# A change to a kernel

A Trainium2 kernel in Tile for eight cores. Each change is traced through the code before it is run; then its result is given, and at the end why.

## The inputs

From the reference program:

~~~python
D_MODEL = 1024
BATCH = 1
SEQ = 2048
DEPTH = 1
CHUNK = 64
HEAD_DIM = 64
EPS = 1e-6
SWA_Q_HEADS = 8
SWA_KV_HEADS = 2
SWA_GROUP = SWA_Q_HEADS // SWA_KV_HEADS
WINDOW = 128
WINDOW_CHUNKS = WINDOW // CHUNK
SB_HEADS = 8
SB_BLOCK = 128
NUM_BUCKETS = 32
MAX_DISTANCE = 128
N_GROUPS = 4
EXPERTS_PER_GROUP = 8
N_EXPERTS = N_GROUPS * EXPERTS_PER_GROUP
TOP_K = 2
D_EXPERT = 512
ROW_BLOCK = 128
A_Q_WIDTH = SWA_Q_HEADS * HEAD_DIM
A_KV_WIDTH = SWA_KV_HEADS * HEAD_DIM
B_WIDTH = SB_HEADS * HEAD_DIM
N_BRANCH = 2
IN_WIDTHS = [A_Q_WIDTH, A_KV_WIDTH, A_KV_WIDTH, B_WIDTH, B_WIDTH, B_WIDTH, N_BRANCH * D_MODEL]
IN_WIDTH = sum(IN_WIDTHS)
IN_SPLITS = [int(v) for v in np.cumsum(IN_WIDTHS)[:-1]]
kernel_name = "hybrid_swa_stickbreak_hmoe_block"
_drawn_inputs = setup_float32
def setup_float32(seed: int = 0) -> dict:
    key = jax.random.key(0)
    ks = jax.random.split(key, 20)
    f32 = jnp.float32
    nrm = lambda k, shape, scale: jax.random.normal(k, shape, f32) * scale
    return {
        "x": nrm(ks[0], (BATCH, SEQ, D_MODEL), 1.0),
        "norm_mix_g": 1.0 + nrm(ks[1], (DEPTH, D_MODEL), 0.02),
        "w_in": nrm(ks[2], (DEPTH, D_MODEL, IN_WIDTH), D_MODEL ** -0.5),
        "b_gate": nrm(ks[3], (DEPTH, N_BRANCH * D_MODEL), 0.02),
        "qa_norm_g": 1.0 + nrm(ks[4], (DEPTH, HEAD_DIM), 0.02),
        "ka_norm_g": 1.0 + nrm(ks[5], (DEPTH, HEAD_DIM), 0.02),
        "sinks": nrm(ks[6], (DEPTH, SWA_Q_HEADS), 0.5),
        "rel_bias_table": nrm(ks[7], (NUM_BUCKETS, SWA_Q_HEADS), 0.1),
        "w_proj_a": nrm(ks[8], (DEPTH, A_Q_WIDTH, D_MODEL), A_Q_WIDTH ** -0.5),
        "w_proj_b": nrm(ks[9], (DEPTH, B_WIDTH, D_MODEL), B_WIDTH ** -0.5),
        "w_out": nrm(ks[10], (DEPTH, D_MODEL, D_MODEL), D_MODEL ** -0.5),
        "norm_ffn_g": 1.0 + nrm(ks[11], (DEPTH, D_MODEL), 0.02),
        "w_group": nrm(ks[12], (DEPTH, D_MODEL, N_GROUPS), D_MODEL ** -0.5),
        "b_group": nrm(ks[13], (DEPTH, N_GROUPS), 0.01),
        "w_router": nrm(ks[14], (DEPTH, D_MODEL, N_EXPERTS), D_MODEL ** -0.5),
        "b_router": nrm(ks[15], (DEPTH, N_GROUPS, EXPERTS_PER_GROUP), 0.01),
        "w1": nrm(ks[16], (DEPTH, N_EXPERTS, D_MODEL, D_EXPERT), D_MODEL ** -0.5),
        "w3": nrm(ks[17], (DEPTH, N_EXPERTS, D_MODEL, D_EXPERT), D_MODEL ** -0.5),
        "w2": nrm(ks[18], (DEPTH, N_EXPERTS, D_EXPERT, D_MODEL), D_EXPERT ** -0.5),
    }
def setup_float32(seed=0):
    import zlib
    import numpy as np
    out = dict(_drawn_inputs(seed))
    spreads = {}
    factors = {'b_gate': 5.142,
     'qa_norm_g': 8.0,
     'ka_norm_g': 7.195,
     'sinks': 8.0,
     'rel_bias_table': 3.117,
     'b_group': 14.067,
     'b_router': 4.218}
    for name, (base, spread) in spreads.items():
        noise = np.random.default_rng([zlib.crc32(name.encode()), seed]).standard_normal(out[name].shape)
        drawn = base * np.exp(spread * noise) if base else spread * noise
        out[name] = __import__('jax').numpy.asarray(drawn.astype(out[name].dtype))
    for name, factor in factors.items():
        out[name] = (out[name] * factor).astype(out[name].dtype)
    return out
def setup_inputs():
    return {k: jnp.asarray(v).astype(jnp.bfloat16) for k, v in setup_float32(0).items()}
~~~

## The kernel

This version passes the check below. Parts that the changes do not touch are left out, as marked.

~~~python
import math
import ml_dtypes
import numpy as np
import concourse.bass as bass
import concourse.tile as tile
from concourse import mybir
from concourse.kernels.custom_comms.operand import get_peer_info
from concourse.libnrt import ArmIdentity
BF = mybir.dt.bfloat16
F32 = mybir.dt.float32
F32R = mybir.dt.float32r
ACT = mybir.ActivationFunctionType
ALU = mybir.AluOpType
AX = mybir.AxisListType
GROUPS = [list(range(8))]
CAP = 32
PHYS = {ArmIdentity(k, n=128).logical: k for k in range(128)}
NEG = -30000.0
EPS = 1e-6
def input_shard_spec() -> dict[str, tuple]:
    eight = ("core_a", "core_b", "hbm")
    return {
        "rel_bias_table": (None, eight),
        "sinks": (None, eight),
    }
def _bucket_onehot():
    rel = np.arange(320) - 191
    n = np.abs(rel)
    nf = np.maximum(n, 1).astype(np.float32)
    large = 8 + (np.log(nf / np.float32(8)) / np.float32(math.log(16.0)) * np.float32(8)).astype(np.int32)
    large = np.minimum(large, 15)
    b = np.where(rel > 0, 16, 0) + np.where(n < 8, n, large)
    return (np.arange(32)[:, None] == b[None, :]).astype(np.float32)
def _consts():
# ... lines 35 to 46 left out
    iota = np.tile(np.arange(32, dtype=np.float32), (128, 1))
# ... lines 48 to 53 left out
    arr = np.concatenate([ident, negtri, negm, tris, ones, band, band0, iota, strip, lom, (i + j == 127), np.tile(np.arange(1, 17), (128, 1)), 2.0 * ident], axis=1)
# ... lines 55 to 63 left out
def kernel(tc: tile.TileContext, ins: dict, outs: list) -> None:
# ... lines 65 to 71 left out
    bscr = nc.dram_tensor("bscr", [1, 320], BF)
    V = nc.vector
    with (
        tc.sbuf_pool(name="const", bufs=1) as cp,
        tc.sbuf_pool(name="slab", bufs=1) as sl,
        tc.psum_pool(name="big", bufs=3) as pb,
        tc.psum_pool(name="acc", bufs=2) as pa,
    ):
        ET = mybir.EngineType
        order = tc.manual_schedule(engines={ET.PE, ET.Activation, ET.Pool, ET.SP, ET.DVE})
        order.__enter__()
        def big():
            return pb.tile([128, 1024], F32, tag="big", name="big")
        def acc():
            return pa.tile([128, 512], F32, tag="acc", name="acc")
        def accb():
            return pa.tile([128, 1024], BF, tag="acc", name="accb")
        def tmp(tag, shape, dt, bufs=1):
            return sl.tile(shape, dt, name=tag, tag=tag, bufs=bufs)
        pid = nc.sync.partition_id()
        pid_a = nc.scalar.partition_id()
        x_own = cp.tile([128, 2, 1024], BF, name="x_own")
        xv = ins["x"][0, :, :].rearrange("(c o i) d -> c o i d", c=4, o=8)
        for c in range(4):
            eng, pp = (nc.sync, pid) if c % 2 == 0 else (nc.scalar, pid_a)
            eng.dma_start(
                out=x_own[(c % 2) * 64:(c % 2) * 64 + 64, c // 2, :],
                in_=xv[c, bass.ds(pp, 1), :, :].rearrange("o i d -> (o i) d"),
            )
        NCON = carr.shape[1]
        con = cp.tile([128, NCON], BF, name="con")
        nc.gpsimd.dma_start(out=con[:, 0:128], in_=ctab[:, 0:128])
        gT = cp.tile([128, 8], BF, name="gT")
# ... lines 105 to 117 left out
        wch = sl.tile([128, 4096], BF, name="wch", tag="F2")[:, 0:3072].rearrange("p (k n) -> p k n", k=8)
        wct = sl.tile([128, 4096], BF, name="wc", tag="F1")
        wc = wct[:, 0:2560].rearrange("p (k n) -> p k n", k=8)
        wkr = wct[:, 2560:3584].rearrange("p (k n) -> p k n", k=8)
        wkb = sl.tile([128, 4096], BF, name="wkb", tag="C1")
# ... lines 123 to 126 left out
        kqb = sl.tile([128, 4096], BF, name="kqb", tag="K")
        kbx = kqb[:, 0:2048]
        qbx = kqb[:, 2048:4096]
        def load_wc(n):
            nc.sync.dma_start(out=wc[:, :, n * 64:(n + 1) * 64], in_=wv[:, :, bass.ds(offs[n], 64)])
        def hold(ap):
            V.memset(ap, 0.0)
# ... lines 134 to 139 left out
        hs = cp.tile([128, 1], BF, name="hs")
        gqk = cp.tile([128, 2], BF, name="gqk")
        mhalf = cp.tile([128, 8], F32, name="mhalf")
        V.memset(mhalf[:], -0.5)
        warm = cp.tile([128, 1], F32, name="warm")
        nc.scalar.activation(warm[:], mhalf[:, 0:1], ACT.Square)
        def rstd_of(dst, ss, n, nf=1):
            V.tensor_scalar(dst, ss, 1.0 / n, EPS, ALU.mult, ALU.add)
            nc.gpsimd.tensor_tensor(dst, dst, mhalf[:, 0:nf], ALU.pow)
        identf = cp.tile([128, 128], F32, name="identf")
        V.tensor_copy(identf[:], ident)
        xT = cp.tile([128, 2, 8, 128], BF, name="xT", tag="h2")
        rbo = cp.tile([128, 4, 64], F32, name="rbo")
        rs2 = cp.tile([128, 2], F32, name="rs2")
        onesf = cp.tile([128, 128], F32, name="onesf")
        V.memset(onesf[:], 1.0)
        o64 = cp.tile([64, 1], F32, name="o64")
        V.memset(o64[:], 1.0 / 64)
        gTf = cp.tile([128, 8], F32, name="gTf")
# ... lines 159 to 169 left out
        def own_rstd():
# ... lines 171 to 175 left out
            nc.gpsimd.tensor_tensor(rs2[:], rs2[:], mhalf[:, 0:2], ALU.pow)
            ps = acc()
            for j in range(2):
                dg = tmp("dg", [128, 128], F32, 2)
# ... lines 180 to 182 left out
        h01 = sl.tile([128, 2, 8, 512], BF, name="h01", tag="B01")
        h23 = sl.tile([128, 2, 8, 512], BF, name="h23", tag="B23")
        hall = [h01[:, 0], h01[:, 1], h23[:, 0], h23[:, 1]]
        rba = sl.tile([64, 4, 512], F32, name="rba", tag="F0")
        def mid_loads():
            nc.gpsimd.dma_start(out=kbx[64:128, 512:2048], in_=stab[:, 512:2048])
            nc.gpsimd.dma_start(out=wkr, in_=wv[:, :, 512:640])
            nc.gpsimd.dma_start(out=con[:, 384:1056], in_=ctab[:, 384:1056])
            nc.gpsimd.dma_start(out=con[:, 1120:NCON], in_=ctab[:, 1120:NCON])
            nc.gpsimd.memset(qbx[64:128, :], 0.0)
        with tc.collective(replica_groups=GROUPS, shared_outs=[h01[:], h23[:], rba[:]], sems=5) as cc:
            for c in (0, 4, 1, 2, 3):
                if c < 4:
# ... lines 196 to 202 left out
                    if c == 1:
                        mid_loads()
                else:
                    inc = cc.remote_dma_broadcast_einops(
                        rba[:], rbo[0:64],
# ... lines 208 to 213 left out
        tbl = cp.tile([32, 1], BF, name="tbl")
        nc.sync.dma_start(out=tbl[:], in_=ins["rel_bias_table"][:, :])
        ohs = cp.tile([32, 320], BF, name="ohs")
        nc.sync.dma_start(out=ohs[:], in_=otab[:, :])
        snk = cp.tile([128, 1], BF, name="snk")
        nc.sync.dma_start(out=snk[:], in_=ins["sinks"][:, :].to_broadcast([128, 1]))
        bg = cp.tile([128, 16], BF, name="bg")
        rb = cp.tile([128, 36], BF, name="rb")
        wr = cp.tile([128, 8, 36], BF, name="wr")
        def late_loads():
            nc.sync.dma_start(out=bg[:], in_=ins["b_gate"][0:1, :].rearrange("o (t p) -> p (o t)", p=128))
            nc.sync.dma_start(out=rb[:, 0:4], in_=ins["b_group"][0:1, :].to_broadcast([128, 4]))
            nc.sync.dma_start(out=rb[:, 4:36], in_=ins["b_router"][0:1, :, :].rearrange("o g e -> o (g e)").to_broadcast([128, 32]))
            nc.sync.dma_start(out=wr[:, :, 0:4], in_=ins["w_group"][0, :, :].rearrange("(k p) n -> p k n", p=128))
            nc.sync.dma_start(out=wr[:, :, 4:36], in_=ins["w_router"][0, :, :].rearrange("(k p) n -> p k n", p=128))
        wqf = sl.tile([128, 8, 64], F32, name="wqf", tag="qk")
        gTb = gTf[:].unsqueeze(2).to_broadcast([128, 8, 128])
        V.tensor_tensor(wch[:, :, 256:384], wc[:, :, 0:128], gTb, ALU.mult)
        for k in range(8):
            nc.scalar.activation(wqf[:, k, :], wc[:, k, 128:192], ACT.Copy, scale=gTf[:, k:k + 1])
        V.tensor_copy(wch[:, :, 0:64], wqf[:])
        V.tensor_tensor(wch[:, :, 192:256], wqf[:], wch[:, :, 0:64], ALU.subtract)
        for k in range(8):
            nc.scalar.activation(
                wch[:, k, 64:192].rearrange("p (v h l) -> p v h l", v=2, h=4),
                wc[:, k, 192:320].rearrange("p (v l h) -> p v h l", v=2, h=4), ACT.Copy, scale=gTf[:, k:k + 1])
        wkf = wkb[:, 2048:4096].bitcast(F32).rearrange("p (k n) -> p k n", k=8)
        def own_kw():
            nc.gpsimd.tensor_tensor(wkf, wkr, gTb, ALU.mult)
        def own_kw2():
            V.tensor_copy(wkh[:, :, 0:128], wkf)
            V.tensor_tensor(wkh[:, :, 128:256], wkf, wkh[:, :, 0:128], ALU.subtract)
        gq8 = cp.tile([128, 2], F32, name="gq8")
        snkf = cp.tile([128, 1], F32, name="snkf")
        lom = cp.tile([128, 1], F32, name="lom")
        def small_consts():
            V.tensor_copy(gq8[:, 1:2], gqk[:, 1:2])
            V.scalar_tensor_tensor(gq8[:, 0:1], gqk[:, 0:1], 0.125, hs[:], ALU.mult, ALU.mult)
            V.tensor_copy(snkf[:], snk[:])
        bias = cp.tile([128, 192], F32, name="bias")
        bias0 = cp.tile([128, 192], F32, name="bias0")
        brow = cp.tile([1, 320], BF, name="brow", tag="brow")
        brev = cp.tile([128, 192], BF, name="brev", tag="brow2")
        def bias_row():
            psb = acc()
            nc.tensor.matmul(psb[0:1, 0:320], tbl[:], ohs[:], start=True, stop=True)
            V.tensor_copy(brow[:], psb[0:1, 0:320])
            nc.sync.dma_start(out=bscr[:, :], in_=brow[:])
            nc.sync.dma_start(out=brev[:], in_=bass.AP(bscr, 0, [[1, 128], [1, 192]]))
        def bias_tile():
            psb2 = acc()
            nc.tensor.matmul(psb2[:, 0:192], flip, brev[:], start=True, stop=True)
            V.tensor_tensor(bias0[:], psb2[:, 0:192], band0, ALU.add)
            V.tensor_tensor(bias[:], psb2[:, 0:192], band, ALU.add)
        vvh = sl.tile([128, 4096], BF, name="vvh", tag="VH")
        vv = vvh[:, 0:2048].rearrange("p (t n) -> p t n", t=16)
        hT = vvh[:, 2048:4096].rearrange("p (c k i) -> p c k i", c=4, k=8)
        def own_h(ks):
            for k in ks:
                V.scalar_tensor_tensor(
                    hT[:, :, k, :].rearrange("p (j c) i -> p j c i", j=2),
                    xT[:, :, k, :].rearrange("p j (c i) -> p j c i", c=2), gTf[:, k:k + 1],
                    rbo[:].rearrange("p (j c) i -> p j c i", j=2), ALU.mult, ALU.mult)
        qaT = sl.tile([128, 2048], F32, name="qaT", tag="Q0")
        kaT = sl.tile([128, 2112], F32, name="kaT", tag="Q1")
        V.memset(kaT[:, 0:64], 0.0)
        s01 = sl.tile([128, 4608], BF, name="s01", tag="S01")
        s2t = sl.tile([128, 5376], BF, name="s2t", tag="S2")
        sp = [s01[:, 0:1280], s01[:, 1280:4608], s2t[:], None]
        DIAG = {0: 0, 1: 512, 3: 896, 2: 1024}
        last = [None]
        psAs = {}
        def sp_block(c, j):
            dd = j - 4 * c
            if dd < 0:
                return sp[c][:, j * 512:(j + 1) * 512], 0
            o = c * 2048 + DIAG[dd]
            return sp[c][:, o:o + 512 - 128 * dd], 128 * dd
        def qkv_b(c):
            cs = slice(c * 512, (c + 1) * 512)
            psB = acc()
            for k in range(8):
                nc.tensor.matmul(psB[:], wch[:, k, 256:384], hall[c][:, k, :], start=(k == 0), stop=(k == 7))
            V.scalar_tensor_tensor(qbx[0:64, cs], psB[0:64, :], 0.125, rba[:, c, :], ALU.mult, ALU.mult)
            V.tensor_tensor(kbx[0:64, cs], psB[64:128, :], rba[:, c, :], ALU.mult)
        def qkv_a(c, q):
            if q == 0:
                psAs[c] = big()
            psA = psAs[c]
            for k in range(8):
                nc.tensor.matmul(
                    psA[:, q * 256:(q + 1) * 256], hall[c][:, k, q * 128:(q + 1) * 128], wch[:, k, 0:256],
                    start=(k == 0), stop=(k == 7),
                )
        qks = {}
        r16 = cp.tile([128, 16], F32, name="r16")
        def qkv_norm(c):
            psA = psAs[c]
            if c == 0:
                psr4 = acc()
                for q in range(16):
                    nc.tensor.matmul(psr4[:, q:q + 1], rba[:, q // 4, (q % 4) * 128:(q % 4 + 1) * 128], o64[:], start=True, stop=True)
                V.tensor_copy(r16[:], psr4[:, 0:16])
            r4 = r16[:, 4 * c:4 * c + 4]
            psAv = psA[:].rearrange("p (q n) -> p q n", q=4)
            V.tensor_tensor(vv[:, 4 * c:4 * c + 4, :], psAv[:, :, 64:192], r4.unsqueeze(2).to_broadcast([128, 4, 128]), ALU.mult)
            qf = tmp("ya", [128, 4, 64], F32, 2)
            V.tensor_copy(qf[:], psAv[:, :, 0:64])
            V.tensor_tensor(qf[:], qf[:], psAv[:, :, 192:256], ALU.add)
            sq = tmp("sq", [128, 4, 128], F32)[:, :, 0:64]
            V.tensor_tensor(sq, qf[:], qf[:], ALU.mult)
            s4 = tmp("s4", [128, 4], F32, 2)
            V.tensor_reduce(s4[:], sq, AX.X, ALU.add)
            V.tensor_tensor(s4[:], s4[:], r4, ALU.mult)
            V.tensor_tensor(s4[:], s4[:], r4, ALU.mult)
            rstd_of(s4[:], s4[:], 64, 4)
            qks[c] = (qf, s4, r4)
        def qkv_norm2(c):
            qf, s4, r4 = qks[c]
            V.tensor_tensor(s4[:], s4[:], r4, ALU.mult)
            qk = tmp("qk", [128, 4, 2, 64], F32)
            V.tensor_tensor(qk[:], qf[:].unsqueeze(2).to_broadcast([128, 4, 2, 64]), s4[:].unsqueeze(2).unsqueeze(3).to_broadcast([128, 4, 2, 64]), ALU.mult)
            qks[c] = qk
        def qkv_t(c):
            cs = slice(c * 512, (c + 1) * 512)
            psT = acc()
            for q in range(4):
                nc.tensor.transpose(psT[:, q * 128:(q + 1) * 128].bitcast(F32R), qks[c][:, q, :, :].rearrange("p a d -> p (a d)").bitcast(F32R), identf[:].bitcast(F32R))
            V.tensor_scalar(qaT[:, cs], psT[:], gq8[:, 0:1], None, ALU.mult)
        kao = tmp("ya", [128, 4, 64], F32, 2)
        kfs = {}
        def own_k(j):
            ps = acc()
            for k in range(8):
                nc.tensor.matmul(ps[:, 0:256], xT[:, j, k, :], wkh[:, k, :], start=(k == 0), stop=(k == 7))
            kf = tmp("yb", [128, 2, 64], F32, 2)
            V.tensor_copy(kf[:].rearrange("p a d -> p (a d)"), ps[:, 0:128])
            V.tensor_tensor(kf[:].rearrange("p a d -> p (a d)"), kf[:].rearrange("p a d -> p (a d)"), ps[:, 128:256], ALU.add)
            GP = nc.gpsimd
            GP.tensor_tensor(kf[:], kf[:], rs2[:, j:j + 1].unsqueeze(2).to_broadcast([128, 2, 64]), ALU.mult)
            k2 = tmp("dg", [128, 2, 64], F32, 2)
            GP.tensor_tensor(k2[:], kf[:], kf[:], ALU.mult)
            kfs[j] = (kf, k2)
        def own_k2(j):
            kf, k2 = kfs[j]
            sk = tmp("sk", [128, 2], F32, 2)
            V.tensor_reduce(sk[:], k2[:], AX.X, ALU.add)
            rstd_of(sk[:], sk[:], 64, 2)
            nc.gpsimd.tensor_tensor(kf[:], kf[:], sk[:].unsqueeze(2).to_broadcast([128, 2, 64]), ALU.mult)
            kfs[j] = kf
        def own_kt():
            psT = acc()
            for j in range(2):
                nc.tensor.transpose(psT[:, j * 128:(j + 1) * 128], kfs[j][:].rearrange("p a d -> p (a d)"), identf[:])
            V.tensor_scalar(kao[:].rearrange("p c i -> p (c i)"), psT[:, 0:256], gq8[:, 1:2], None, ALU.mult)
            kav = kaT[:, 64:2112].rearrange("p (c n) -> p c n", c=4)
            with tc.collective(replica_groups=GROUPS, shared_outs=[kaT[:]], sems=1) as cc:
                inc = cc.remote_dma_broadcast_einops(
                    kav, kao[:], remote_sem=cc.sems[0], repeat="R p c i -> S p c (R i)")
                cc.wait_inc(cc.sems[0], inc, acquire=[kav])
        def z_pair(c, jp):
            cs = slice(c * 512, (c + 1) * 512)
            z = big()
            for d in range(2):
                nc.tensor.matmul(z[:, d * 512:(d + 1) * 512], kbx[:, (jp + d) * 128:(jp + d + 1) * 128], qbx[:, cs], start=True, stop=True)
            last[0] = nc.scalar.activation(sp[c][:, jp * 512:(jp + 2) * 512], z[:], ACT.Softplus)
        def z_diag(c):
            z = big()
            z2 = acc()
            for d in range(4):
                w = 512 - 128 * d
                dst = z2[:, 0:256] if d == 2 else z[:, DIAG[d]:DIAG[d] + w]
                nc.tensor.matmul(dst[:, 0:128], ident, negm, start=True, stop=False, skip_group_check=True)
                nc.tensor.matmul(dst, kbx[:, (4 * c + d) * 128:(4 * c + d + 1) * 128], qbx[:, c * 512 + d * 128:(c + 1) * 512], start=False, stop=True, skip_group_check=True)
            nc.scalar.activation(sp[c][:, c * 2048:c * 2048 + 1024], z[:], ACT.Softplus)
            last[0] = nc.scalar.activation(sp[c][:, c * 2048 + 1024:c * 2048 + 1280], z2[:, 0:256], ACT.Softplus)
        zb = cp.tile([128, 32], BF, name="zb")
        V.memset(zb[:], 0.0)
        def colsum(c):
            cs = slice(c * 512, (c + 1) * 512)
            S = acc()
            for g in range(2):
                o0 = 64 + 32 * g
                nc.tensor.matmul(S[o0:o0 + 32, :], zb[:], xT[:, 0, 0:4, :], start=True, stop=False, skip_group_check=True)
            nb = 4 * c + 4
            for j in range(nb):
                spj, lo = sp_block(c, j)
                o0 = 64 + 32 * (j % 2)
                i = j // 2
                nc.tensor.matmul(S[o0:o0 + 32, lo:512], strip[:, 15 - i:47 - i], spj, start=False, stop=(j >= nb - 2), skip_group_check=True)
            if c == 0:
                V.tensor_copy(lom[:], lomb[:, 0:1])
            hi = tmp("hi", [128, 512], BF)
            V.tensor_copy(hi[64:128, :], S[64:128, :])
            V.scalar_tensor_tensor(qbx[64:128, cs], hi[64:128, :], lom[64:128, :], S[64:128, :], ALU.mult, ALU.add)
        wgs = []
        def load_wg(g):
            wg = sl.tile([128, 8, 512], BF, name=f"wg{g}", tag=f"C{g % 2}")
            if g == 0:
                hold(wg[0:1, 0, 0:1])
            nc.sync.dma_start(out=wg[:], in_=wv[:, :, 2304 + g * 512:2304 + (g + 1) * 512])
            wgs.append(wg)
        es = {}
        ss_ = {}
        def swa_scores(c):
            psS = big()
            for q in range(4):
                t = 4 * c + q
                nc.tensor.matmul(psS[:, q * 256:q * 256 + 192], qaT[:, t * 128:(t + 1) * 128].bitcast(F32R), kaT[:, t * 128:t * 128 + 192].bitcast(F32R), start=True, stop=True)
            s = tmp("s", [128, 4, 192], F32, 2)
            psSv = psS[:].rearrange("p (q n) -> p q n", q=4)[:, :, 0:192]
            if c == 0:
                V.tensor_tensor(s[:, 0, :], psSv[:, 0, :], bias0[:], ALU.add)
                V.tensor_tensor(s[:, 1:4, :], psSv[:, 1:4, :], bias[:].unsqueeze(1).to_broadcast([128, 3, 192]), ALU.add)
            else:
                V.tensor_tensor(s[:], psSv, bias[:].unsqueeze(1).to_broadcast([128, 4, 192]), ALU.add)
            m = tmp("m", [128, 4], F32, 2)
            V.tensor_reduce(m[:], s[:], AX.X, ALU.max)
            V.tensor_scalar(m[:], m[:], snkf[:], -1.0, ALU.max, ALU.mult)
            ss_[c] = (s, m)
        def swa_exp(c):
            s, m = ss_[c]
            den = tmp("den", [128, 5], F32, 2)
            e = tmp("e", [128, 4, 256], BF, 2)
            for q in range(4):
                i = nc.scalar.activation(e[:, q, 64:256], s[:, q, :], ACT.Exp, bias=m[:, q:q + 1], accum_out=den[:, q:q + 1])
            i = nc.scalar.activation(m[:], m[:], ACT.Exp, bias=snkf[:])
            ss_[c] = (e, m, den)
        def swa_nrm(c):
            e, m, den = ss_[c]
            V.tensor_tensor(den[:, 0:4], den[:, 0:4], m[:], ALU.add)
            V.reciprocal(den[:, 0:4], den[:, 0:4])
            for q in range(4):
                V.tensor_scalar(e[:, q, 64:256], e[:, q, 64:256], den[:, q:q + 1], None, ALU.mult)
            es[c] = e
        def alloc_sp3():
            sp[3] = sl.tile([128, 7424], BF, name="sp3", tag="B01")[:]
        zq = {c: [lambda c=c, jp=jp: z_pair(c, jp) for jp in range(0, 4 * c, 2)] + [lambda c=c: z_diag(c)] for c in range(4)}
        A = lambda c, q: (lambda: qkv_a(c, q))
        items = [
            (lambda: qkv_b(0), None), (lambda: qkv_a(0, 0), 0), (lambda: qkv_a(0, 1), None),
            (lambda: (qkv_b(1), load_wg(0), late_loads()), None), (lambda: (qkv_a(0, 2), own_h((0, 1)), own_kw()), None),
            (lambda: (qkv_a(0, 3), own_h((2, 3)), qkv_norm(0)), None),
            (lambda: (qkv_a(1, 0), own_h((4, 5))), 1), (lambda: (qkv_a(1, 1), own_h((6, 7))), None), (lambda: (qkv_norm2(0), qkv_b(2), small_consts(), bias_row()), None),
            (lambda: (qkv_a(1, 2), own_kw2()), None), (lambda: qkv_t(0), None), (lambda: (qkv_a(1, 3), qkv_norm(1), alloc_sp3()), None),
            (lambda: qkv_b(3), 2), (lambda: (qkv_a(2, 0), own_k(0)), 3), (lambda: (qkv_a(2, 1), qkv_norm2(1)), None),
            (lambda: (qkv_a(2, 2), own_k(1), own_k2(0)), None), (lambda: qkv_t(1), None),
            (lambda: (qkv_a(2, 3), own_k2(1), qkv_norm(2)), None),
            (A(3, 0), None), (lambda: (qkv_a(3, 1), qkv_norm2(2)), None),
            (lambda: (qkv_a(3, 2), own_kt(), load_wg(1)), None), (lambda: qkv_t(2), None),
            (lambda: (qkv_a(3, 3), qkv_norm(3), bias_tile()), None),
            (lambda: swa_scores(0), None), (lambda: (qkv_norm2(3), swa_scores(1)), None), (lambda: qkv_t(3), None),
        ]
        avail, done = [], []
        left = {}
        for fn, c in items:
            fn()
            if done and done[0][1] <= 0:
                colsum(done.pop(0)[0])
            done = [(d, n - 1) for d, n in done]
            if c is not None:
                avail += [(c, z) for z in zq[c]]
                left[c] = len(zq[c])
            elif avail:
                d, z = avail.pop(0)
                z()
                left[d] -= 1
                if left[d] == 0:
                    done.append((d, 1))
        while avail:
            d, z = avail.pop(0)
            z()
            left[d] -= 1
            if left[d] == 0:
                done.append((d, 1))
        late_sums = [d for d, n in done]
        wps = sl.tile([128, 2, 4, 1024], BF, name="wps", tag="B23")
        for b, nm in enumerate(("w_proj_a", "w_proj_b")):
            nc.sync.dma_start(out=wps[:, b], in_=ins[nm][0, :, :].rearrange("(p h) n -> p h n", h=4))
        wos = [sl.tile([128, 4, 1024], BF, name=f"wo{b}", tag=f"F{b}") for b in range(2)]
        wov = ins["w_out"][0, :, :].rearrange("(k p) n -> p k n", p=128)
        for b in range(2):
            nc.sync.dma_start(out=wos[b][:], in_=wov[:, 4 * b:4 * b + 4, :])
        yra = cp.tile([128, 4, 4, 64], BF, name="yra")
        yrb = cp.tile([128, 4, 4, 64], BF, name="yrb")
        for i in range(2):
            e = tmp("e", [128, 4, 256], BF, 2)
            V.memset(e[:, :, 0:64], 0.0)
        tgt = cp.tile([128, 2, 16, 128], BF, name="tg")
        bgf = cp.tile([128, 16], F32, name="bgf")
        V.tensor_scalar(bgf[:], bg[:], 0.5, None, ALU.mult)
        def gates(u):
            ps = acc()
            for f in range(2):
                ft = 2 * u + f
                for k in range(8):
                    nc.tensor.matmul(ps[:, f * 256:(f + 1) * 256], wgs[u // 2][:, k, (ft % 4) * 128:(ft % 4 + 1) * 128], hT[:, :, k, :], start=(k == 0), stop=(k == 7))
            st_ = tmp("sq" if u % 2 else "qk", [128, 512], F32)
            V.tensor_copy(st_[:], ps[:])
            for f in range(2):
                ft = 2 * u + f
                nc.scalar.activation(
                    tgt[:, :, ft, :], st_[:, f * 256:(f + 1) * 256].rearrange("p (j t) -> p j t", j=2),
                    ACT.Tanh, bias=bgf[:, ft:ft + 1], scale=0.5)
        def swa_out(c):
            e = es[c]
            psT = accb()
            for q in range(4):
                nc.tensor.transpose(psT[:, q * 256:q * 256 + 128], e[:, q, 0:128], ident)
                nc.tensor.transpose(psT[:, q * 256 + 128:q * 256 + 256], e[:, q, 128:256], ident)
            pT = tmp("pT", [128, 1024], BF, 2)
            V.tensor_copy(pT[:], psT[:])
            es[c] = pT
        def swa_av(c):
            pT = es[c]
            psY = acc()
            for q in range(4):
                t = 4 * c + q
                if t:
                    nc.tensor.matmul(psY[:, q * 128:(q + 1) * 128], vv[:, t - 1, :], pT[:, q * 256:q * 256 + 128], start=True, stop=False)
                nc.tensor.matmul(psY[:, q * 128:(q + 1) * 128], vv[:, t, :], pT[:, q * 256 + 128:q * 256 + 256], start=(t == 0), stop=True)
            ya = tmp("ya", [64, 512], BF, 2)
            V.tensor_copy(ya[:], psY[0:64, :])
            send(yra, ya[:], c, cc.sems[c])
        def sb_steps(c):
            cs0 = c * 512
            st = {}
            nfull = 4 * c
            def L_full(jp):
                L = big()
                for d in range(2):
                    j = jp + d
                    dst = L[:, d * 512:(d + 1) * 512]
                    nc.tensor.matmul(dst, kbx[:, j * 128:(j + 1) * 128], qbx[:, cs0:cs0 + 512], start=True, stop=False)
                    nc.tensor.matmul(dst, negtri, sp_block(c, j)[0], start=False, stop=True)
                aT = tmp("a", [128, 1024], BF, 4)
                i = nc.scalar.activation(aT[:], L[:], ACT.Exp)
                st[jp] = aT
            def L_diag():
                L = big()
                L2 = big()
                for d in range(4):
                    j = nfull + d
                    w = 512 - 128 * d
                    dst = L2[:, 0:256] if d == 2 else L[:, DIAG[d]:DIAG[d] + w]
                    nc.tensor.matmul(dst[:, 0:128], ident, negm, start=True, stop=False, skip_group_check=True)
                    nc.tensor.matmul(dst, kbx[:, j * 128:(j + 1) * 128], qbx[:, cs0 + 128 * d:cs0 + 512], start=False, stop=False, skip_group_check=True)
                    nc.tensor.matmul(dst, negtri, sp_block(c, j)[0], start=False, stop=True, skip_group_check=True)
                aT = tmp("a", [128, 1024], BF, 4)
                i = nc.scalar.activation(aT[:], L[:], ACT.Exp)
                aT2 = tmp("a", [128, 1024], BF, 4)
                i = nc.scalar.activation(aT2[:, 0:256], L2[:, 0:256], ACT.Exp)
                st["d"] = (aT, aT2)
            def AV_full(jp):
                if jp == 0:
                    st["Y"] = acc()
                for d in range(2):
                    nc.tensor.matmul(st["Y"][:], vv[:, jp + d, :], st[jp][:, d * 512:(d + 1) * 512], start=(jp + d == 0), stop=False, skip_group_check=True)
            def AV_diag():
                if c == 0:
                    st["Y"] = acc()
                aT, aT2 = st["d"]
                for d in range(4):
                    w = 512 - 128 * d
                    src = aT2[:, 0:256] if d == 2 else aT[:, DIAG[d]:DIAG[d] + w]
                    nc.tensor.matmul(st["Y"][:, 128 * d:512], vv[:, nfull + d, :], src, start=(c == 0 and d == 0), stop=(d == 3), skip_group_check=True)
                yb = tmp("yb", [64, 512], BF, 2)
                V.tensor_copy(yb[:], st["Y"][64:128, :])
                send(yrb, yb[:], c, cc.sems[4 + c])
            res = [(lambda jp=jp: L_full(jp), lambda jp=jp: AV_full(jp)) for jp in range(0, nfull, 2)]
            return res + [(L_diag, AV_diag)]
        gffn = cp.tile([128, 1024], BF, name="gffn", tag="gbc")
        nc.gpsimd.dma_start(out=gffn[:], in_=ins["norm_ffn_g"][0:1, :].to_broadcast([128, 1024]))
        h2 = cp.tile([128, 2, 1024], BF, name="h2", tag="h2")
        x2 = [tgt[:, j].rearrange("p f t -> p (f t)").bitcast(F32) for j in range(2)]
        P, PwT = [None, None], [None, None]
        rt = [None]
        def small(shape, nm, dt=F32):
            return cp.tile(shape, dt, name=nm)
        mgs = {}
        sss = {}
        def merge(j, hook=None):
            mg = tmp("mg", [128, 8, 128], BF)
            for f2 in range(2):
                ps = big()
                for b in range(2):
                    yr = (yra, yrb)[b]
                    for f in range(4):
                        for h in range(4):
# ... lines 603 to 606 left out
                            )
                t1 = tmp("sq", [128, 512], F32)
                t2 = tmp("qk", [128, 512], F32)
                V.scalar_tensor_tensor(t1[:], tgt[:, j, 4 * f2:4 * f2 + 4, :].rearrange("p f t -> p (f t)"), 1.0, ps[:, 0:512], ALU.add, ALU.mult)
                V.scalar_tensor_tensor(t2[:], tgt[:, j, 8 + 4 * f2:12 + 4 * f2, :].rearrange("p f t -> p (f t)"), 1.0, ps[:, 512:1024], ALU.add, ALU.mult)
                V.tensor_tensor(mg[:, 4 * f2:4 * f2 + 4, :].rearrange("p f t -> p (f t)"), t1[:], t2[:], ALU.add)
                if hook and f2 == 0:
# ... lines 614 to 616 left out
        def merge_out(j):
            mg = mgs[j]
            xg = tmp("junk", [128, 1024], BF)
            ss = tmp("ss", [128, 2], F32, 2)
            pss = [acc() for _ in range(2)]
            for kg in range(2):
                for half in range(2):
# ... lines 624 to 628 left out
            for half in range(2):
                hs_ = slice(half * 512, (half + 1) * 512)
                V.scalar_tensor_tensor(xg[:, hs_], pss[half][:], 0.5, gffn[:, hs_], ALU.mult, ALU.mult)
                nc.scalar.activation(h2[:, j, hs_], pss[half][:], ACT.Square, scale=0.5, accum_out=ss[:, half:half + 1])
                nc.scalar.activation(x2[j][:, hs_], pss[half][:], ACT.Copy, scale=0.5)
            sss[j] = ss
            xgs[j] = xg
        def merge_ss(j):
            ss = sss[j]
            V.scalar_tensor_tensor(ss[:, 0:1], ss[:, 0:1], 1024.0 * EPS, ss[:, 1:2], ALU.add, ALU.add)
            nc.gpsimd.tensor_tensor(ss[:, 0:1], ss[:, 0:1], mhalf[:, 0:1], ALU.pow)
        def merge_norm(j):
            nc.scalar.activation(h2[:, j, :], xgs[j][:], ACT.Copy, scale=sss[j][:, 0:1])
        lg = small([128, 2, 36], "lg")
        h2Tt = [None, None]
        def logits_t(j):
            psT = pb.tile([128, 2048], BF, tag="big", name="psT")
            for k in range(8):
                nc.tensor.transpose(psT[:, k * 128:(k + 1) * 128], xgs[j][:, k * 128:(k + 1) * 128], ident)
            h2Tt[j] = tmp("h2T", [128, 8, 128], BF)
            V.tensor_copy(h2Tt[j][:], psT[:, 0:1024].rearrange("p (k t) -> p k t", k=8))
        def logits(j):
            psl = acc()
            for k in range(8):
                nc.tensor.matmul(psl[:, 0:36], h2Tt[j][:, k, :], wr[:, k, :], start=(k == 0), stop=(k == 7))
            V.scalar_tensor_tensor(lg[:, j, :], psl[:, 0:36], sss[j][:, 0:1], rb[:], ALU.mult, ALU.add)
# ... lines 655 to 660 left out
        def route(j):
            V.tensor_reduce(gmx[:, j:j + 1], lg[:, j, 0:4], AX.X, ALU.max)
            goh = small([128, 4], f"goh{j}")
            V.tensor_scalar(goh[:], lg[:, j, 0:4], gmx[:, j:j + 1], 1e30, ALU.is_lt, ALU.mult)
            V.tensor_tensor(
                ems[:, j, :].rearrange("p (g e) -> p g e", g=4), lg[:, j, 4:36].rearrange("p (g e) -> p g e", g=4),
                goh[:].unsqueeze(2).to_broadcast([128, 4, 8]), ALU.subtract)
            V.max(m8[:, j, :], ems[:, j, :])
            V.tensor_scalar(Mt[:, j, :], ems[:, j, :], m8[:, j, 1:2], None, ALU.is_ge)
            V.tensor_scalar(offs_[:, j, :], Mt[:, j, :], -1000.0, 1000.0, ALU.mult, ALU.add)
        rks = [None, None]
        def route_b(j):
            psr = acc() if j else big()
            if j:
                nc.tensor.matmul(psr[:, 0:32], ones, Mt[:, 0, :], start=True, stop=False)
            nc.tensor.matmul(psr[:, 0:32], tris, Mt[:, j, :], start=(j == 0), stop=True)
            rk = small([128, 32], f"rk{j}", BF)
            rks[j] = rk
            V.tensor_tensor(rk[:], psr[:, 0:32], offs_[:, j, :], ALU.add)
            P[j] = tmp("e", [128, 32, 32], BF, 2)
        def route_p(j, h):
            rkv = rks[j][:].rearrange("p (c e) -> p c e", e=4)
            pv = P[j][:].rearrange("p (c e) s -> p c e s", e=4)
            io = iota32.unsqueeze(1).unsqueeze(1)
            V.tensor_tensor(
                pv[:, :, 2 * h:2 * h + 2, :], rkv[:, :, 2 * h:2 * h + 2].unsqueeze(3).to_broadcast([128, 8, 2, 32]),
                io.to_broadcast([128, 8, 2, 32]), ALU.is_equal)
        Pws = [None, None]
        wms = [None, None]
        def route_weights():
            for j in range(2):
                V.tensor_scalar(gd[:, j, :], lg[:, j, 0:4], gmx[:, j:j + 1], None, ALU.subtract)
            ge = small([128, 2, 4], "ge")
            nc.scalar.activation(ge[:], gd[:], ACT.Exp)
            dm = small([128, 2], "dm")
            V.tensor_tensor(dm[:], m8[:, :, 1], m8[:, :, 0], ALU.subtract)
            de = small([128, 2], "de")
            nc.scalar.activation(de[:], dm[:], ACT.Exp)
            gs = small([128, 2], "gs")
            V.tensor_reduce(gs[:], ge[:], AX.X, ALU.add)
            W1 = small([128, 2], "W1")
            V.tensor_scalar(W1[:], de[:], 1.0, None, ALU.add)
            V.tensor_tensor(W1[:], W1[:], gs[:], ALU.mult)
            V.reciprocal(W1[:], W1[:])
            W2 = small([128, 2], "W2")
            V.tensor_tensor(W2[:], W1[:], de[:], ALU.mult)
            W12 = small([128, 2], "W12")
            V.tensor_tensor(W12[:], W1[:], W2[:], ALU.subtract)
            for j in range(2):
                wm = small([128, 32], f"wm{j}")
                wms[j] = wm
                V.tensor_scalar(wm[:], ems[:, j, :], m8[:, j, 0:1], W12[:, j:j + 1], ALU.is_equal, ALU.mult)
                V.scalar_tensor_tensor(wm[:], Mt[:, j, :], W2[:, j:j + 1], wm[:], ALU.mult, ALU.add)
                Pws[j] = tmp("pT", [128, 4, 2, 8, 16], BF, 2)
                pv = P[j][:].rearrange("p (c e) (b s) -> p e b c s", e=4, b=2)
                wv_ = wm[:].rearrange("p (c e) -> p e c", e=4)
                for e in range(4):
                    for b in range(2):
                        nc.gpsimd.tensor_tensor(Pws[j][:, e, b], pv[:, e, b], wv_[:, e, :].unsqueeze(2).to_broadcast([128, 8, 16]), ALU.mult)
        def route_T(j):
            psT = accb()
            for a in range(8):
                nc.tensor.transpose(psT[:, a * 128:(a + 1) * 128], Pws[j][:, a // 2, a % 2].rearrange("p c s -> p (c s)"), ident)
            PwT[j] = tmp("s", [128, 8, 128], BF, 2)
            V.tensor_copy(PwT[j][:], psT[:].rearrange("p (a t) -> p a t", a=8))
        wx = {}
        def wslot(nm, tag, half=None):
            return sl.tile([128, 4096], BF, name=nm, tag=tag)[:]
        def load_w(dst, which, e):
            ee = pid * 4 + e
            kk = 4 if which == "w2" else 8
            v = dst.rearrange("p (k n) -> p k n", k=kk)
            nc.sync.dma_start(out=v, in_=ins[which][0, bass.ds(ee, 1), :, :].rearrange("o (k p) n -> p (o k) n", p=128))
            wx[(which, e)] = v
        with tc.collective(replica_groups=GROUPS, shared_outs=[yra[:], yrb[:]], sems=8) as cc:
            def send(dst, src, c, sem):
                inc = cc.remote_dma_broadcast_einops(
                    dst[:, :, c, :], src, remote_sem=sem,
                    rearrange="R (h l) (S i) -> S (R l) h i", sizes={"h": 4, "l": 16},
                )
                cc.wait_inc(sem, inc, acquire=[dst[:, :, c, :]])
            seq = []
            for c in range(4):
                seq += [(c, n, s) for n, s in enumerate(sb_steps(c))]
            G, X, N, T, O, S = gates, swa_exp, swa_nrm, swa_out, swa_av, swa_scores
            extra = {
                0: [(X, 0)] + [(colsum, d) for d in late_sums] + [(G, 0), (X, 1)], 1: [(N, 0), (G, 1)], 2: [(T, 0), (S, 2)], 3: [(O, 0), (N, 1), (X, 2)], 4: [(T, 1), (G, 2)],
                5: [(O, 1), (S, 3)], 6: [(N, 2), (G, 3)], 7: [(T, 2), (X, 3), (G, 4)], 8: [(O, 2), (G, 5)], 9: [(N, 3)],
                10: [(T, 3), (G, 6), (lambda _: V.tensor_scalar(gffn[:], gffn[:], 32.0, None, ALU.mult), 0)], 11: [(O, 3), (G, 7)], 13: [(merge, 0)],
            }
            pend = []
            for n, (c, _, (lf, av)) in enumerate(seq):
                lf()
                ex = list(extra.get(n, []))
                if ex:
                    fn, a = ex.pop(0)
                    fn(a)
                pend.append(av)
                if len(pend) > 2:
                    pend.pop(0)()
                for fn, a in ex:
                    fn(a)
                if n in (1, 6):
                    load_wg(2 + n // 6)
                if n == 10:
                    for w_, tg_ in (("w1", "F2"), ("w3", "Q0"), ("w2", "Q1")):
                        load_w(wslot("wx0" + w_, tg_), w_, 0)
                if n == 15:
                    load_w(wslot("wx3w1", "C0"), "w1", 3)
                    load_w(wslot("wx3w3", "C1"), "w3", 3)
            while pend:
                pend.pop(0)()
            merge_out(0)
            merge_ss(0)
        e1ab = sl.tile([128, 2, 4096], BF, name="e1ab", tag="B01")
        load_w(e1ab[:, 0], "w1", 1)
        load_w(e1ab[:, 1], "w3", 1)
        gps = {}
        def gather_mm(ps, h, d2, j):
            for d in range(2):
                dt_ = 2 * d2 + d
                nc.tensor.matmul(
                    ps[:, d * 512:(d + 1) * 512], h2[:, j, dt_ * 128:(dt_ + 1) * 128],
                    P[j][:].rearrange("p (c e) s -> p c e s", e=4)[:, :, 2 * h:2 * h + 2, :], start=(j == 0), stop=(j == 1))
        def pre_gather(d2):
            gps[(0, d2)] = big()
            gather_mm(gps[(0, d2)], 0, d2, 0)
        def warm_pe(n):
            d = big()
            for _ in range(n):
                nc.tensor.matmul(d[:, 0:512], ident, x_own[:, 0, 0:512], start=True, stop=True)
        merge_norm(0)
        logits_t(0)
        merge(1, lambda: logits(0))
        route(0)
        merge_out(1)
        route_b(0)
        route_p(0, 0)
        merge_ss(1)
        warm_pe(2)
        logits_t(1)
        warm_pe(4)
        logits(1)
        merge_norm(1)
        route(1)
        route_p(0, 1)
        warm_pe(3)
        pre_gather(0)
        route_b(1)
        pre_gather(1)
        pre_gather(2)
        route_p(1, 0)
        route_p(1, 1)
        e2ab = sl.tile([128, 2, 4096], BF, name="e2ab", tag="B23")
        load_w(e2ab[:, 0], "w1", 2)
        load_w(e2ab[:, 1], "w3", 2)
        load_w(wslot("wx1w2", "F0"), "w2", 1)
        load_w(wslot("wx2w2", "F1"), "w2", 2)
        xs = [sl.tile([128, 2, 8, 8, 32], BF, name=f"xs{i}", tag=("S01", "S2")[i]) for i in range(2)]
        xrt = [sl.tile([128, 2, 8, 8, 32], BF, name=f"xr{i}", tag=("K", "VH")[i]) for i in range(2)]
        xr = [xrt[e // 2][:, e % 2] for e in range(4)]
        with tc.collective(replica_groups=GROUPS, shared_outs=[t[:] for t in xrt], sems=4) as cc:
            for h in range(2):
                for d2 in range(4):
                    if (h, d2) in gps:
                        ps = gps[(h, d2)]
                    else:
                        ps = big()
                        gather_mm(ps, h, d2, 0)
                    gather_mm(ps, h, d2, 1)
                    src = ps[:].rearrange("p (k c e s) -> p e c k s", k=2, c=8, e=2)
                    for e in range(2):
                        if d2 % 2:
                            nc.scalar.activation(xs[h][:, e, :, 2 * d2:2 * d2 + 2, :], src[:, e], ACT.Copy)
                        else:
                            V.tensor_copy(xs[h][:, e, :, 2 * d2:2 * d2 + 2, :], src[:, e])
                for e in (2 * h, 2 * h + 1):
# ... lines 838 to 842 left out
        route_weights()
        psn = acc()
        for j in range(2):
            nc.tensor.matmul(psn[:, 0:32], ones, Mt[:, j, :], start=(j == 0), stop=(j == 1))
# ... lines 847 to 852 left out
        yr2 = [sl.tile([128, 2, 2, 2, 512], BF, name=f"yr2{i}", tag=("S01", "S2")[i]) for i in range(2)]
        ov = out[0, :, :].rearrange("(c r i) d -> c i r d", c=4, r=8)
        fin = []
        tk = cp.tile([1, 1], BF, name="tk")
        hts = {}
        def up(e):
            ht = tmp("a", [128, 4, 2, 128], BF, 4)
            w13 = (wx[("w1", e)], wx[("w3", e)])
            for f2 in range(2):
                ps = big()
                for b in range(2):
                    for f in range(2):
                        ft = 2 * f2 + f
                        for k in range(8):
                            nc.tensor.matmul(ps[:, b * 512 + f * 256:b * 512 + (f + 1) * 256], w13[b][:, k, ft * 128:(ft + 1) * 128], xr[e][:, :, k, :].rearrange("p r (b s) -> p b r s", b=2), start=(k == 0), stop=(k == 7))
                sg = tmp("hi", [128, 512], BF)
                nc.scalar.activation(sg[:], ps[:, 0:512], ACT.Silu)
                V.tensor_tensor(ht[:, 2 * f2:2 * f2 + 2, :, :].rearrange("p f b t -> p (f b t)"), sg[:], ps[:, 512:1024], ALU.mult)
            hts[e] = ht
        def blank(i):
            f = sl.tile([128, 8, 2, 512], BF, name=f"fin{i}", tag="B01" if i == 0 else "B23")
            fin.append(f)
# ... lines 875 to 883 left out
        with tc.collective(replica_groups=GROUPS, shared_outs=[t[:] for t in yr2] + [f[:] for f in fin], sems=12) as cc:
# ... lines 885 to 902 left out
            def spill(n):
# ... lines 904 to 911 left out
                V.tensor_tensor(pf[:], pf[:], full[:], ALU.mult)
                eq = tmp("sq", [128, 16, 32], F32)
                V.tensor_tensor(
                    eq[:], pf[:].unsqueeze(1).to_broadcast([128, 16, 32]),
                    slot1.unsqueeze(2).to_broadcast([128, 16, 32]), ALU.is_equal)
                pr = tmp("qk", [128, 16, 32], F32)
                sel_ = small([128, 3, 16], "selw")
                V.tensor_tensor(pr[:], eq[:], iota32.unsqueeze(1).to_broadcast([128, 16, 32]), ALU.mult)
# ... lines 920 to 937 left out
                ET_ = mybir.EngineType
                with tc.For_i(0, n, 1) as it:
                    ex = nc.values_load(eidx[0:1, bass.ds(it, 1)], engines=(ET_.SP,), min_val=0, max_val=31)
                    vs = []
                    for w_, dst in (("w1", w1s), ("w3", w3s), ("w2", w2s)):
                        kk = 4 if w_ == "w2" else 8
                        v = dst.rearrange("p (k n) -> p k n", k=kk)
                        nc.sync.dma_start(out=v, in_=ins[w_][0, bass.ds(ex, 1), :, :].rearrange("o (k p) n -> p (o k) n", p=128))
# ... lines 946 to 965 left out
            def combine(half, j, es_):
                if es_[0] == 0:
                    pcs[half, j] = acc()
                for e in es_:
                    for b in range(2):
                        nc.tensor.matmul(
                            pcs[half, j][:], PwT[j][:, 2 * e + b, :], yr2[e // 2][:, e % 2, half, b, :],
                            start=(e == 0 and b == 0), stop=(e == 3 and b == 1))
            def finish(half, j, of):
                V.tensor_tensor(of[:, j, :], pcs[half, j][:], x2[j][:, half * 512:(half + 1) * 512], ALU.add)
# ... lines 976 to 990 left out
            def store(half, j, us=(0, 1)):
                for arm in tc.SwitchCoreId([ET.SP], n=128):
                    if arm.logical % 8 == 0:
                        for u in us:
                            nc.sync.dma_start(
                                out=ov[2 * j + u][:, :, half * 512:(half + 1) * 512], in_=fin[half][u * 64:u * 64 + 64, :, j, :])
# ... lines 997 to 1000 left out
            def tick():
                nc.gpsimd.memset(tk[:], 0.0)
                nc.sync.dma_start(out=bscr[:, 0:1], in_=tk[:])
# ... lines 1004 to 1021 left out
~~~

## The check

Each version is built for the chip and then run in the instruction-level simulator with its race detector on. The run must end, and the outputs must be finite and agree with the reference within bounds. A version can fail by a data race, a semaphore race, a deadlock, NaN or inf, wrong values, a read of memory that it has not written, or a refusal by the build. The simulator fills memory that was never written with NaN and refuses most reads of bytes that still belong to an earlier tile. Tile gives a tile its slot at its first write; tiles of one tag take their slots in the order in which the code first writes them, while other ready work may be reordered; a deadlock over slots is found when the kernel is built.

## Change 1, to the kernel above

~~~diff
--- before.py
+++ after.py
@@ -446,6 +446,22 @@
             for q in range(4):
                 V.tensor_scalar(e[:, q, 64:256], e[:, q, 64:256], den[:, q:q + 1], None, ALU.mult)
             es[c] = e
+        tgt = cp.tile([128, 2, 16, 128], BF, name="tg")
+        bgf = cp.tile([128, 16], F32, name="bgf")
+        V.tensor_scalar(bgf[:], bg[:], 0.5, None, ALU.mult)
+        def gates(u):
+            ps = acc()
+            for f in range(2):
+                ft = 2 * u + f
+                for k in range(8):
+                    nc.tensor.matmul(ps[:, f * 256:(f + 1) * 256], wgs[u // 2][:, k, (ft % 4) * 128:(ft % 4 + 1) * 128], hT[:, :, k, :], start=(k == 0), stop=(k == 7))
+            st_ = tmp("sq" if u % 2 else "qk", [128, 512], F32)
+            V.tensor_copy(st_[:], ps[:])
+            for f in range(2):
+                ft = 2 * u + f
+                nc.scalar.activation(
+                    tgt[:, :, ft, :], st_[:, f * 256:(f + 1) * 256].rearrange("p (j t) -> p j t", j=2),
+                    ACT.Tanh, bias=bgf[:, ft:ft + 1], scale=0.5)
         def alloc_sp3():
             sp[3] = sl.tile([128, 7424], BF, name="sp3", tag="B01")[:]
         zq = {c: [lambda c=c, jp=jp: z_pair(c, jp) for jp in range(0, 4 * c, 2)] + [lambda c=c: z_diag(c)] for c in range(4)}
@@ -462,7 +478,7 @@
             (A(3, 0), None), (lambda: (qkv_a(3, 1), qkv_norm2(2)), None),
             (lambda: (qkv_a(3, 2), own_kt(), load_wg(1)), None), (lambda: qkv_t(2), None),
             (lambda: (qkv_a(3, 3), qkv_norm(3), bias_tile()), None),
-            (lambda: swa_scores(0), None), (lambda: (qkv_norm2(3), swa_scores(1)), None), (lambda: qkv_t(3), None),
+            (lambda: (qkv_norm2(3), swa_scores(0)), None), (lambda: (gates(1), qkv_t(3)), None), (lambda: swa_scores(1), None),
         ]
         avail, done = [], []
         left = {}
@@ -499,22 +515,6 @@
         for i in range(2):
             e = tmp("e", [128, 4, 256], BF, 2)
             V.memset(e[:, :, 0:64], 0.0)
-        tgt = cp.tile([128, 2, 16, 128], BF, name="tg")
-        bgf = cp.tile([128, 16], F32, name="bgf")
-        V.tensor_scalar(bgf[:], bg[:], 0.5, None, ALU.mult)
-        def gates(u):
-            ps = acc()
-            for f in range(2):
-                ft = 2 * u + f
-                for k in range(8):
-                    nc.tensor.matmul(ps[:, f * 256:(f + 1) * 256], wgs[u // 2][:, k, (ft % 4) * 128:(ft % 4 + 1) * 128], hT[:, :, k, :], start=(k == 0), stop=(k == 7))
-            st_ = tmp("sq" if u % 2 else "qk", [128, 512], F32)
-            V.tensor_copy(st_[:], ps[:])
-            for f in range(2):
-                ft = 2 * u + f
-                nc.scalar.activation(
-                    tgt[:, :, ft, :], st_[:, f * 256:(f + 1) * 256].rearrange("p (j t) -> p j t", j=2),
-                    ACT.Tanh, bias=bgf[:, ft:ft + 1], scale=0.5)
         def swa_out(c):
             e = es[c]
             psT = accb()
@@ -744,7 +744,7 @@
                 seq += [(c, n, s) for n, s in enumerate(sb_steps(c))]
             G, X, N, T, O, S = gates, swa_exp, swa_nrm, swa_out, swa_av, swa_scores
             extra = {
-                0: [(X, 0)] + [(colsum, d) for d in late_sums] + [(G, 0), (X, 1)], 1: [(N, 0), (G, 1)], 2: [(T, 0), (S, 2)], 3: [(O, 0), (N, 1), (X, 2)], 4: [(T, 1), (G, 2)],
+                0: [(X, 0)] + [(colsum, d) for d in late_sums] + [(G, 0), (X, 1)], 1: [(N, 0)], 2: [(T, 0), (S, 2)], 3: [(O, 0), (N, 1), (X, 2)], 4: [(T, 1), (G, 2)],
                 5: [(O, 1), (S, 3)], 6: [(N, 2), (G, 3)], 7: [(T, 2), (X, 3), (G, 4)], 8: [(O, 2), (G, 5)], 9: [(N, 3)],
                 10: [(T, 3), (G, 6), (lambda _: V.tensor_scalar(gffn[:], gffn[:], 32.0, None, ALU.mult), 0)], 11: [(O, 3), (G, 7)], 13: [(merge, 0)],
             }
~~~

### Trace

1. Hunks in order.
 - Hunk 1: the `tgt` and `bgf` tiles, the instruction `V.tensor_scalar(bgf[:], bg[:], 0.5, None, ALU.mult)` and `def gates(u)` move up, ahead of `alloc_sp3`, `zq` and `items`. Touches `bg`, `bgf`, `tgt`, tags "sq"/"qk", an acc bank, `wgs`, `hT`.
 - Hunk 2: the last three items become `(qkv_norm2(3), swa_scores(0))`, `(gates(1), qkv_t(3))`, `swa_scores(1)`. Touches big, acc, "s", "m", "qk", "sq".
 - Hunk 3: deletes the old place of the moved block, which stood after the item loops.
 - Hunk 4: `extra[1]` loses `(G, 1)`.

2. Space. No tile grows or is added; `tgt` and `bgf` are the same cp tiles under the same names. No sum is needed.

3. Item order, first new item. Does `swa_scores(0)` have its inputs? It reads `qaT[:, 0:512]`, written by `qkv_t(0)`; `kaT[:, 0:576]`, from the memset and `own_kt()`; `bias0`/`bias` from `bias_tile()`; and `snkf` from `small_consts()`. All are called in earlier items. `qkv_norm2(3)` reads `qks[3]`, set by `qkv_norm(3)` in the item just before. It closes there.

4. Second new item. `gates(1)` has u=1, so ft=2,3 and `wgs[0]` with columns 256:384 and 384:512. `load_wg(0)` ran in the fourth item, so the list holds `wgs[0]`, and its DMA writes the whole tile. `hT` has k=0..7 filled by the four `own_h` calls, the last in the item with `qkv_a(1, 1)`. The PSUM output is one acc tile: two groups of 256 fp32 columns in one 2 KiB bank. The groups run one after the other, f=0 ending with `stop=(k == 7)` before f=1 starts. The Trainium skill's PSUM page says a first-flag matmul clears bits and not data over the bank, so the finished f=0 sums survive.

5. Staging in the same call. `st_` takes tag "sq" with bufs=1. The previous "sq" holder is `qkv_norm(3)`'s square, last read by its `tensor_reduce`, issued earlier on DVE. The Activation readers of `st_` free it for the later "sq" user `gates(3)`. Could "qk" be upset? `gates(1)` does not take it; `qkv_t(3)` reads `qks[3]` in tag "qk" afterwards, and the next taker is `gates(0)` in `extra[0]`. Slots line up.

6. Third new item. `swa_scores(1)` reads `qaT[:, 512:1024]` from `qkv_t(1)` and takes the second "s" slot of two; its first later competitor is `swa_scores(2)` in `extra[2]`, after `X,0` in `extra[0]` has consumed the first. It closes. In hunk 4, the u values called are 1, then 0, 2..7, so every `tgt` column block ft=0..15 is still written once.

7. The moved plain instruction. It is not inside any function, so it is emitted where it stands. Who writes `bg` before it? The only allocation is `bg = cp.tile([128, 16], BF, name="bg")`, and the only printed write is `nc.sync.dma_start(out=bg[:], in_=ins["b_gate"]...)`, inside `def late_loads()`. That function is called in one place, the item `(lambda: (qkv_b(1), load_wg(0), late_loads()), None)`.

8. Running it by hand: at the definition of `items` nothing has been called; the loop `for fn, c in items: fn()` comes after, and its fourth trip issues the `bg` DMA. In the old code the read stood after both item loops, hence after the write. Now `bgf` is computed before trip 1. Could a left-out line write `bg`? The gaps up to line 213 precede the allocation, and the code between the allocation and the moved line is printed; no write of `bg` appears there.

9. Does dependency tracking rescue it? Tile records read-after-write from accesses already traced. At the read no write to `bg` is known, so the later DMA is at most held behind the read. Waiting for a write that program order places later is not something the tracking provides. The read therefore meets a tile with no written bytes; at its trace it has not even got a slot from a first write.

10. Consequence. `bg` bytes are unwritten when DVE reads them, on every schedule. If the read were let through, `bgf` would be NaN, enter `ACT.Tanh` as bias and reach `tgt`, `merge` and the output; the first event is still the unwritten read.

11. Weighing: the reordered items and `gates(1)` hold up; the moved `bgf` read precedes its only producer with certainty. Forecast: the version fails with a read of never-written memory, `bg`. A build refusal or NaN is a less likely label for the same fault.

Verdict before the run: it reads memory that it has not written, or goes out of bounds (chance of passing: 4 in 100).

### Result

The version read memory that it had not written, or went out of bounds.

~~~text
concourse.bass_interp.WorkerFailure: Worker process crashed during simulation: 1 (exit code 1), 3 (exit code 1), 5 (exit code 1), 6 (exit code 1), 7 (exit code 1), 8 (exit code 1)
Worker 1 raised RuntimeError: Attempt to read data for sbuf tensor bg_218 (id: 35) accessed memory that's uninitialized
(The other workers' errors are in this exception's `raised`, and on stderr.)
~~~

## Trying a fix

Steps 7 and 8 found it: `bg_218` in worker 1's message is `bg`, read by the moved `bgf` line before `late_loads()` runs. The read must follow that call and precede `gates(1)`; the old place is too late, so it goes into that item.

~~~diff
--- before.py
+++ after.py
@@ -449,5 +449,6 @@
         tgt = cp.tile([128, 2, 16, 128], BF, name="tg")
         bgf = cp.tile([128, 16], F32, name="bgf")
-        V.tensor_scalar(bgf[:], bg[:], 0.5, None, ALU.mult)
+        def gate_bias():
+            V.tensor_scalar(bgf[:], bg[:], 0.5, None, ALU.mult)
         def gates(u):
             ps = acc()
@@ -479,5 +480,5 @@
             (lambda: (qkv_a(3, 2), own_kt(), load_wg(1)), None), (lambda: qkv_t(2), None),
             (lambda: (qkv_a(3, 3), qkv_norm(3), bias_tile()), None),
-            (lambda: (qkv_norm2(3), swa_scores(0)), None), (lambda: (gates(1), qkv_t(3)), None), (lambda: swa_scores(1), None),
+            (lambda: (qkv_norm2(3), swa_scores(0)), None), (lambda: (gate_bias(), gates(1), qkv_t(3)), None), (lambda: swa_scores(1), None),
         ]
         avail, done = [], []
~~~

The fourth item issues the `bg` DMA, so the deferred read waits for it, and `bgf` is complete before either Tanh of `gates(1)`. No tile is added. The new risk is a DVE wait on an SP load, but that load is issued many items earlier and needs nothing from later DVE work. The early use of "sq" and an acc bank follows its last holders in order. A second fault hidden by the first is unlikely. Chance of passing: 91 in 100.

The patched version was refused by the build.

~~~text
[INTERNAL_ERROR] [NCC_INLA001] Unhandled exception with message: === BIR verification failed ===
Reason: Instruction output is consumed by FP32r matmult I-455 but is not rounded to FP32r
Instruction: I-137
Opcode: TensorCopy
Instruction Source: (TensorCopy: I-137)Source Kernel "test_kernel:timed_kernel"File "kernel.py",line 150
~~~

### A second try, on top of the first

The unwritten read of `bg` is not in the new message, which is a refusal by the build. It does not show the first cause wrong. Line 150 is `V.tensor_copy(identf[:], ident)`, the TensorCopy I-137: it writes plain fp32. The only printed matmuls that take `identf` as FP32r are the transposes of `qkv_t`, so I-455 is likely one of them. Neither line was edited. Why the verifier accepts them before the change and not after is not shown. A repair must make the dtype of the producer and the consumer agree. Reading as F32, as `own_kt` already reads `identf`, does that without rounding any data. `swa_scores` has the same pattern with `qaT` and `kaT`, so its bitcasts go too.

~~~diff
--- before.py
+++ after.py
@@ -339,5 +339,5 @@
             psT = acc()
             for q in range(4):
-                nc.tensor.transpose(psT[:, q * 128:(q + 1) * 128].bitcast(F32R), qks[c][:, q, :, :].rearrange("p a d -> p (a d)").bitcast(F32R), identf[:].bitcast(F32R))
+                nc.tensor.transpose(psT[:, q * 128:(q + 1) * 128], qks[c][:, q, :, :].rearrange("p a d -> p (a d)"), identf[:])
             V.tensor_scalar(qaT[:, cs], psT[:], gq8[:, 0:1], None, ALU.mult)
         kao = tmp("ya", [128, 4, 64], F32, 2)
@@ -420,5 +420,5 @@
             for q in range(4):
                 t = 4 * c + q
-                nc.tensor.matmul(psS[:, q * 256:q * 256 + 192], qaT[:, t * 128:(t + 1) * 128].bitcast(F32R), kaT[:, t * 128:t * 128 + 192].bitcast(F32R), start=True, stop=True)
+                nc.tensor.matmul(psS[:, q * 256:q * 256 + 192], qaT[:, t * 128:(t + 1) * 128], kaT[:, t * 128:t * 128 + 192], start=True, stop=True)
             s = tmp("s", [128, 4, 192], F32, 2)
             psSv = psS[:].rearrange("p (q n) -> p q n", q=4)[:, :, 0:192]
~~~

No printed matmul then reads an fp32 tile as FP32r, so I-137 has no printed FP32r consumer. Shapes, tiles, banks and the order of instructions stay the same, and plain fp32 operands should not make the scores less exact. The `bg` repair stays in place. The risks are an FP32r matmul in a left-out line with an unrounded producer, and a fault that the refusal hid, since no simulation result of the first patch was shown. Chance of passing: 72 in 100.

The patched version passed the check.

The run confirms the patched version, which was not run on a chip. The patch cures the unwritten read and keeps the new item order, but gives up the FP32r reading in `qkv_t` and `swa_scores`; neither hunk was tested alone. "A repair must make the dtype of the producer and the consumer agree" is too strong: the kernel above passes with those bitcasts. The first patch's forecast of a pass was wrong: the build refused it. By the stated check a version is built before it is simulated, and the first version reached the simulator with the same FP32r lines.

## Why change 1 failed

The deciding rule, that never-written memory may as a rule not be read, comes from the stated check. Before the change the read stood after both item loops, and that place protected it.

The refusal states a second rule: an FP32r matmul needs an input that its producer rounded to FP32r. The `identf` copy writes plain F32, and the last patch removes the printed FP32r readers. The same copy and transposes stand in the kernel above, which passes, so the runs do not show what set the refusal off.

By the code a chip would be harmed by the early read too (not run): `bgf` would be half of whatever bytes `bg` held, no printed line rewrites it, and every printed `ACT.Tanh` takes it as bias.

The trace in hindsight. The read of `bg` was forecast as it happened. Steps 7 and 8 decided it, and they hold. The last run bears out the numbers of steps 3 to 6 as far as order and slots go: `kaT[:, 0:576]` is 3*128+192, ft=2,3 give columns 256:384 and 384:512, and the u values 1, 0, 2..7 cover all 16 `tgt` blocks.

The first result shows the uninitialized read, neither a build refusal nor a NaN. The trace named no second fault. The refusal over an operand's dtype came with the first patch, and it does not make step 11's "hold up" false: that judgement is about the order of reads and writes and the slots.

To carry over. When a block of definitions is hoisted, separate the lines that run at once from the bodies that run when called. For each immediate read, find the call that issues its producer and check that this call is traced earlier. A repaired version can be refused over lines that the repair did not touch, so it has to be built and run itself.
